# A change to a kernel

A Trainium2 kernel in raw Bass. Each change is traced through the code before it is run; then its result is given, and at the end why.

## The inputs

From the reference program:

~~~python
D_MODEL = 1024
BATCH = 1
SEQ = 128
DEPTH = 2
DEC_BATCH = 1
DEC_SEQ = 512
PAST_LEN = 256
GRID_W = 64
N_MIXERS = 2
N_GLA_LAYERS = (DEPTH + 1) // 2
N_DIFF_LAYERS = DEPTH // 2
GLA_HEADS = 4
GLA_DK = D_MODEL // 2 // GLA_HEADS
GLA_DV = D_MODEL // GLA_HEADS
GLA_HK = GLA_HEADS * GLA_DK
GLA_HV = GLA_HEADS * GLA_DV
GLA_RANK = 16
GLA_TAU = 16.0
GLA_CHUNK = 64
DIFF_HEADS = 8
DIFF_DH = D_MODEL // DIFF_HEADS // 2
DIFF_DV = 2 * DIFF_DH
ROPE_THETA = 10000.0
Q_BLOCK = 128
D_FF = (((8 * D_MODEL + 2) // 3 + 255) // 256) * 256
EPS = 1e-6
kernel_name = 'hybrid_gla_diffattn_diffusion_step'
_drawn_inputs = setup_inputs
def setup_inputs(seed: int = 0) -> dict:
    key = jax.random.key(seed)
    ks = iter(jax.random.split(key, 40))
    f32 = jnp.float32
    def nrm(shape, scale):
        return jax.random.normal(next(ks), shape, f32) * scale
    D = D_MODEL
    NG, ND = N_GLA_LAYERS, N_DIFF_LAYERS
    return {
        'x_prompt': nrm((BATCH, SEQ, D), 1.0),
        'x_sample': nrm((DEC_BATCH, DEC_SEQ, D), 1.0),
        'state_gla_fwd': nrm((DEC_BATCH, NG, GLA_HEADS, GLA_DK, GLA_DV), 1.0),
        'state_gla_bwd': nrm((DEC_BATCH, NG, GLA_HEADS, GLA_DK, GLA_DV), 1.0),
        'cache_diff_k': nrm((DEC_BATCH, ND, PAST_LEN, DIFF_HEADS, 2, DIFF_DH), 1.0),
        'cache_diff_v': nrm((DEC_BATCH, ND, PAST_LEN, DIFF_HEADS, DIFF_DV), 1.0),
        'c': nrm((DEC_BATCH, D), 1.0),
        'c_ctx': nrm((D,), 1.0),
        'w_ada': nrm((DEPTH, D, 6 * D), 0.5 * D ** -0.5),
        'b_ada': nrm((DEPTH, 6 * D), 0.01),
        'g_mix_norm': 1.0 + nrm((DEPTH, D), 0.02),
        'g_ffn_norm': 1.0 + nrm((DEPTH, D), 0.02),
        'w_gla_in': nrm((NG, D, 2 * GLA_HK + 2 * GLA_HV), D ** -0.5),
        'w_gla_g1': nrm((NG, 2, D, GLA_RANK), D ** -0.5),
        'w_gla_g2': nrm((NG, 2, GLA_RANK, GLA_HK), GLA_RANK ** -0.5),
        'b_gla_g': nrm((NG, 2, GLA_HK), 0.1),
        'g_gla_head': 1.0 + nrm((NG, GLA_DV), 0.02),
        'w_gla_out': nrm((NG, GLA_HV, D), GLA_HV ** -0.5),
        'w_diff_qkv': nrm((ND, D, 3 * D), D ** -0.5),
        'lam_q': nrm((ND, 2, DIFF_DH), 0.1),
        'lam_k': nrm((ND, 2, DIFF_DH), 0.1),
        'g_diff_head': 1.0 + nrm((ND, DIFF_DV), 0.02),
        'w_diff_out': nrm((ND, DIFF_HEADS * DIFF_DV, D), (DIFF_HEADS * DIFF_DV) ** -0.5),
        'w_ffn_gate': nrm((DEPTH, D, D_FF), D ** -0.5),
        'w_ffn_up': nrm((DEPTH, D, D_FF), D ** -0.5),
        'w_ffn_down': nrm((DEPTH, D_FF, D), D_FF ** -0.5),
        'g_final': 1.0 + nrm((D,), 0.02),
    }
def setup_inputs(seed=0):
    import zlib
    import numpy as np
    out = dict(_drawn_inputs(seed))
    spreads = {}
    factors = {'state_gla_fwd': 8.0,
     'state_gla_bwd': 8.0,
     'g_ffn_norm': 7.358,
     'g_gla_head': 8.0,
     'lam_k': 7.208,
     'g_diff_head': 64.0,
     'g_final': 7.78,
     'cache_diff_k': 3.278}
    for name, (base, spread) in spreads.items():
        noise = np.random.default_rng([zlib.crc32(name.encode()), seed]).standard_normal(out[name].shape)
        drawn = base * np.exp(spread * noise) if base else spread * noise
        out[name] = __import__('jax').numpy.asarray(drawn.astype(out[name].dtype))
    for name, factor in factors.items():
        out[name] = (out[name] * factor).astype(out[name].dtype)
    return out
~~~

## The kernel

This version passes the check below. Parts that the changes do not touch are left out, as marked.

~~~python
import math
from contextlib import ExitStack
import concourse.bass as bass
from concourse import mybir
F32 = mybir.dt.float32
F32R = mybir.dt.float32r
ALU = mybir.AluOpType
ACT = mybir.ActivationFunctionType
AX_X = mybir.AxisListType.X
P = 128
D = 1024
KD = D // P
NS, NP = 512, 128
T = NS + NP
NT = T // P
TW = T + 4
HALF = T // 2
EPS = 1e-6
DEPTH = 2
GH, DK, DV = 4, 128, 256
RANK, TAU = 16, 16.0
CH = 64
NCH = T // CH
SCH = NS // CH
AH, DH = 8, 64
# ... lines 26 to 30 left out
FT = FF // P
HT = FT // 2
AB = 12
# ... lines 34 to 37 left out
FFN = [GLA_OUT + 4, 0]
FHALF = HT + 4
DIF_IN = FFN[0] + 2 * FHALF
# ... lines 41 to 43 left out
def head_unit(h, j):
    n = 3 * h + j
    return DIF_IN + n // 2, n % 2
def program(nc, x_prompt, x_sample, state_f, state_b, cache_k, cache_v, c, c_ctx, w_ada, b_ada, g_mix, g_ffn,
# ... lines 48 to 50 left out
    with ctx:
# ... lines 52 to 66 left out
        def sem(name):
            return ctx.enter_context(nc.semaphore(name))
        x = keep("x", [P, KD, T])
        h_at = cursor[0]
        h_hi = keep("h_hi", [P, KD, TW], F32R)
        h_lo = keep("h_lo", [P, KD, TW], F32R)
# ... lines 73 to 80 left out
        mods = keep("mods", [P, 2 * 48, 2])
# ... lines 82 to 93 left out
            def take(name, shape, dt=F32):
                t, here[0] = at(name, shape, dt, here[0])
                here[0] = (here[0] + 31) // 32 * 32
                return t
# ... lines 98 to 100 left out
        take = carve(0)
        o_buf = take("o_buf", [P, KD, T])
        take = carve(0)
# ... lines 104 to 106 left out
        take = carve(53 * KB)
# ... lines 108 to 110 left out
        take = carve(20 * KB)
        sq_acc = take("sq_acc", [P, T])
        sq = [take(f"sq{s}", [P, T]) for s in range(2)]
        var = take("var", [P, T])
        rstd = take("rstd", [P, T])
# ... lines 116 to 120 left out
        take = carve(0)
# ... lines 122 to 125 left out
        take = carve(20 * KB)
# ... lines 127 to 151 left out
        take = carve(20 * KB)
# ... lines 153 to 156 left out
        take = carve(43 * KB)
# ... lines 158 to 161 left out
        vv = [take(f"vv{s}", [P, KT, P]) for s in range(2)]
        q_f, k_f, v_f = take("q_f", [P, T]), take("k_f", [P, T]), take("v_f", [P, T])
        wt = [take(f"wt{s}", [P, SK // P, 2 * P]) for s in range(2)]
# ... lines 165 to 170 stand in the diff
            return at(name, shape, dt, unit_at + 4 * (KD + skip) * P)[0]
        k_past, k_new = behind(raw_at[0], "k_past", [P, 2, P]), behind(raw_at[0], "k_new", [P, P], skip=2)
        lam_in = behind(hi_at[0], "lam_in", [P, 2, 2 * DH])
        wtp = behind(hi_at[1], "wtp", [P, P])
        take = carve(0)
        y_tok = take("y_tok", [P, NT, D])
        take = carve(43 * KB)
        y_t = [take(f"y_t{s}", [P, T]) for s in range(2)]
        acc = [psum(f"acc{s}", [P, 2, 512]) for s in range(2)]
# ... lines 180 to 186 left out
        hi_ready, lo_ready = sem("hi_ready"), sem("lo_ready")
        unit_mm = sem("unit_mm")
        acc_free = [sem(f"acc_free{s}") for s in range(2)]
# ... lines 190 to 195 left out
        gain_ready = sem("gain_ready")
# ... lines 197 to 203 left out
        ss_mm, var_ready, ln_ready, y0_ready, newton = (sem("ss_mm"), sem("var_ready"), sem("ln_ready"),
                                                        sem("y0_ready"), sem("newton"))
        h_read, sh_hi, sh_lo, silu_ready, hidf_ready = (sem("h_read"), sem("sh_hi"), sem("sh_lo"), sem("silu_ready"),
                                                        sem("hidf_ready"))
        xn_ready, hf_ready, hh_ready, h_ready = sem("xn_ready"), sem("hf_ready"), sem("hh_ready"), sem("h_ready")
# ... lines 209 to 217 left out
        o_sq, on_step, on_act, o_scaled = sem("o_sq"), sem("on_step"), sem("on_act"), sem("o_scaled")
        buf_mm = [sem(f"buf_mm{b}") for b in range(3)]
        buf_free = [sem(f"buf_free{b}") for b in range(3)]
# ... lines 221 to 226 stand in the diff
        mx_done = [[sem(f"mx_done{q}{m}") for m in range(2)] for q in range(NS // P)]
        mxp_done = sem("mxp_done")
        rc_step, t_ready, w_ready = ([sem(f"{n}{q}") for q in range(NT)] for n in ("rc_step", "t_ready", "w_ready"))
        os_ready, ob_ready = sem("os_ready"), sem("ob_ready")
# ... lines 231 to 240 stand in the diff
            return w.rearrange("(k p) n -> p k n", p=P)[:, 0:kt, col]
        w_in0, w_out0, w_qkv0, w_dout0 = w_in[0], w_out[0], w_qkv[0], w_dout[0]
# ... lines 243 to 297 left out
        def buf_of(h, name):
            return turn_no[name, h] % NB
        def count_of(h, name):
            return turn_no[name, h] // NB
        def live(h):
            return 0 <= h < AH
        ADA_TAIL = 16
        ADA_FFN = 17
        ADA_UP = [{3: 18, 6: 19}, {0: 20, 4: 21}]
        ADA_NORM2 = 22
# ... lines 308 to 320 left out
        def _(sp):
# ... lines 322 to 338 left out
            def first_block_rows(half, i):
                for j in range(2):
                    k = 2 * i + j
                    src = w_ada[0, k * P:(k + 1) * P, 0:4 * 512].rearrange("p (v h n) -> p v h n", v=2, h=2)
# ... lines 343 to 372 left out
            def ffn(layer):
                for half in range(2):
# ... lines 375 to 379 left out
                    with sp.Fori(0, KD // 2) as i:
                        for s in range(2):
                            load(first + HT + i, s, cols(down, bass.ds(i * 2 * P + s * P, P), HT), HT)
            out_pairs(GLA_OUT, w_out0)
            ffn(0)
            def head_load(h, j):
                if h < AH:
                    load(*head_unit(h, j), cols(w_qkv0, slice(j * D + h * P, j * D + (h + 1) * P)))
# ... lines 388 to 395 stand in the diff
                        .then_inc(rot_in[c], 16)
            for j in range(3):
                head_load(0, j)
            for h in range(AH):
# ... lines 400 to 407 left out
            sp.wait_ge(v_out, 16 * AH)
            sp.wait_ge(k_out, 16 * AH)
            ffn(1)
            for k in range(KD):
                sp.wait_ge(y_copied, 2 * k + 2)
                sp.dma_start(y_sample[0].rearrange("(t p) d -> p t d", p=P)[:, :, k * P:(k + 1) * P],
                             y_tok[:, 0:NS // P, k * P:(k + 1) * P]).then_inc(y_out, 16)
                sp.dma_start(y_prompt[0][:, k * P:(k + 1) * P], y_tok[:, NS // P, k * P:(k + 1) * P])\
                    .then_inc(y_out, 16)
            sp.wait_ge(y_out, 16 * 2 * KD)
        @block.gpsimd
        def _(pool):
            def ada_block(b):
                layer = b // AB
                wl = w_ada[layer].rearrange("(k p) n -> p k n", p=P)
                for q in range(4):
                    pool.wait_ge(ada_mm, 4 * b + (q - 3 if b > 4 else 0))
                    pool.dma_start(a_raw[q][:, :, :], wl[:, 2 * q:2 * q + 2, bass.ds(b % AB * 512, 512)])\
                        .then_inc(a_in[q], 16)
# ... lines 427 to 483 left out
            pool.wait_ge(v_out, 16 * AH)
            pool.wait_ge(k_out, 16 * AH)
# ... lines 486 to 488 left out
        def _(pe):
            def tile_products(slot, k, kt, hi, lo, out=None, more=0):
                out = acc[slot] if out is None else out
                for n, (w, a) in enumerate(((w_hi, hi), (w_hi, lo), (w_lo, hi))):
                    for s in range(2):
                        mm = pe.matmul(out[:, s, 0:HALF + s * more], w[slot][:, k * P:(k + 1) * P],
                                       a(k)[:, s * HALF:(s + 1) * HALF + s * more],
                                       start=(k == 0 and n == 0), stop=(k == kt - 1 and n == 2))
                return mm
            def gemm(pair, slot, kt, hi, lo, gaps={}, arrive=None, more=0, passed=False):
                pe.wait_ge(lo_ready, unit(pair, slot) + 1)
                if not (isinstance(pair, int) and pair == 0):
                    pe.wait_ge(acc_free[slot], pair)
                for k in range(kt):
                    if arrive:
                        arrive(k)
                    mm = tile_products(slot, k, kt, hi, lo, more=more)
                    if k == kt - 1:
# ... lines 507 to 524 stand in the diff
                return h_hi[:, k, :]
            def h_lo_k(k):
                return h_lo[:, k, :]
# ... lines 528 to 537 left out
            def ada_block(b):
                if ada_group(b)[0] == b:
                    pe.wait_ge(ada_mod, b)
                ada_sums(b, misc).then_inc(ada_mm, 4)
            def ada_turn(b):
                if not ada_ends(b):
                    return
                pe.wait_ge(ada_row, b + 1 - ADA_GLA)
                pe.wait_ge(pick_ready, 1)
                ada_columns(b, misc)
# ... lines 548 to 565 left out
            def sum_squares(n):
                pe.wait_ge(sq_added, added_before(n + 1))
                parts = (sq_acc,) if n in LATE else (sq_acc, sq[(KD - 1) % 2])
                for part, squares in enumerate(parts):
                    if part:
                        pe.wait_ge(sq_ready, KD * n)
                    for s in range(2):
                        mm = pe.matmul(work2[:, s, 0:HALF], ones[:, :], squares[:, s * HALF:(s + 1) * HALF],
                                       start=(part == 0), stop=(part == len(parts) - 1))
                mm.then_inc(ss_mm, 1)
# ... lines 576 to 694 left out
            def gla_unit(h, u, a, b):
                if not gla_live(h) or (h == 0 and u == 0):
                    return
                pair, slot = 3 * h + u // 2, u % 2
# ... lines 699 to 791 left out
            def projection(first, l, begun=False):
                def one(i, peel, last=False):
                    def arrive(k):
                        pe.wait_ge(ol_ready, KD * l + k + 1)
# ... lines 796 to 802 left out
            def ffn(layer, n, beside=None, blocks=({}, {})):
                for half in range(2):
# ... lines 805 to 808 left out
                    if half == 0:
                        pe.wait_ge(sh_lo, LATE[n] + 1)
                        up(0, ({6: [lambda: sum_squares(n)]},
                               {2: [lambda: ada_block(beside)], 6: [lambda: ada_turn(beside)]} if beside else {}),
                           lambda k: pe.wait_ge(h_ready, KD * n + k + 1))
# ... lines 814 to 820 left out
                    def down(i, peel):
                        def arrive(k):
                            pe.wait_ge(hidl_ready, HT * (2 * layer + half) + k + 1)
                        for slot in range(2):
                            gemm(first + HT + i, slot, HT, lambda k: hid_hi[:, k, :], lambda k: hid_lo[:, k, :], {},
                                 arrive if peel and slot == 0 else None)
# ... lines 827 to 843 stand in the diff
                    pe.wait_ge(acc_free[1], DIF_IN + 1)
                return bufs[b]
            def unit_steps(h, j, a, b):
                if h == AH:
# ... lines 848 to 852 left out
                pair, slot = head_unit(h, j)
                if a == 0:
                    pe.wait_ge(lo_ready, unit(pair, slot) + 1)
                    if h == 0:
                        pe.wait_ge(acc_free[0], pair)
                    elif slot == 0:
                        pe.wait_ge(acc_free[1], pair)
# ... lines 860 to 866 stand in the diff
                if a == 0:
                    pe.wait_ge(lo_ready, unit(DIF_OUT, slot) + 1)
                    pe.wait_ge(acc_free[1 - slot], DIF_OUT)
# ... lines 870 to 872 left out
                for k in range(a, b):
                    pe.wait_ge(ol_ready, KD + k + 1)
                    mm = tile_products(slot, k, KD, h_hi_k, h_lo_k)
                    if k == KD - 1:
                        mm.then_inc(unit_mm, 1)
            def turn(h, name, tiles):
                out = begin(h, name)
                for t, tile in enumerate(tiles):
                    mm = pe.transpose(out[:, t * P:(t + 1) * P], tile, ident[:, :])
                mm.then_inc(buf_mm[buf_of(h, name)], 1)
# ... lines 883 to 896 stand in the diff
                pe.wait_ge(qs_lo, h + 1)
                pe.wait_ge(ks_lo, h + 1)
                pe.wait_ge(kc_lo, h + 1)
            def map_products(h, outs, cols, keys, names=None):
                for n, (qq, kk) in enumerate(((q_hi, kk_hi), (q_hi, kk_lo), (q_lo, kk_hi))):
                    for m in range(2):
                        rows = slice(m * DH, (m + 1) * DH)
                        mm = pe.matmul(outs[m], qq[h % 2][rows, cols], kk[h % 2][rows, keys], start=(n == 0), stop=(n == 2))
                        if names and n == 2:
                            mm.then_inc(buf_mm[buf_of(h, names[m])], 1)
# ... lines 907 to 949 left out
            def o_squares_sum(h):
# ... lines 951 to 957 left out
                mm.then_inc(buf_mm[buf_of(h, "SS")], 1)
            def period(p):
# ... lines 960 to 978 left out
                w_turn(p, 2)
                unit_steps(p + 1, 2, 5, 8)
# ... lines 981 to 987 stand in the diff
            out_steps(1, 0, KD - 1)
            ada_block(ADA_LAST)
            out_steps(0, KD - 1, KD)
            ada_turn(ADA_LAST)
            out_steps(1, KD - 1, KD)
            projection(DIF_OUT, 1, begun=True)
# ... lines 994 to 1004 left out
        def _(act):
            def split_hi(pair, slot, kt=KD):
                act.wait_ge(raw_in[slot], 16 * (pair + 1))
                if not (isinstance(pair, int) and pair == 0):
                    act.wait_ge(unit_mm, unit(pair, slot) - 1)
                act.activation(w_hi[slot][:, 0:kt * P], w_raw[slot][:, 0:kt * P], ACT.Copy).then_inc(hi_ready, 1)
            def squares(n, k, avail):
# ... lines 1012 to 1015 left out
                    act.activation(sq_acc[:, :], x[:, k, :], ACT.Square).then_inc(sq_ready, 1)
                else:
# ... lines 1018 to 1026 stand in the diff
                act.activation(y, y, ACT.Exp, scale=-0.5).then_inc(y0_ready, 1)
            def modulate(n, a=0, b=KD):
                l, part = n // 2, n % 2
# ... lines 1030 to 1043 stand in the diff
                    return
                act.wait_ge(ada_mm, 4 * b + 4)
                act.activation(a_row[:, :], misc, ACT.Copy).then_inc(ada_row, b + 1 - ada_group(b)[0])
# ... lines 1047 to 1070 left out
            def gate_read(h, d):
# ... lines 1072 to 1077 left out
                src = gla_buf(h, f"Z{d}").rearrange("p (s n) -> p s n", s=2)[:, :, 0:HALF]
                act.activation(za[d][:, :].rearrange("p (s n) -> p s n", s=2), src, ACT.Identity,
                               bias=vecs[:, bias_col(h, d)]).then_inc(gla_freed(h, f"Z{d}")[0], 1)
# ... lines 1081 to 1203 left out
                r_read(p, 1)
            for p in range(-1, GH + 1):
                gla_period(p)
# ... lines 1207 to 1218 stand in the diff
                def square(k):
                    squares(n, k, lambda: act.wait_ge(acc_free[k % 2], first + k // 2 + 1))
                last = KD // 2 - 1
                for i in range(last):
                    if not (begun and i == 0):
                        split_hi(first + i, 1)
                    split_hi(first + i + 1, 0)
                    square(2 * i)
                    square(2 * i + 1)
                split_hi(first + last, 1)
                act.wait_ge(gain_ready, 2 * (n + 1))
                sh = n // 2 * 48 + 24
# ... lines 1231 to 1239 stand in the diff
                for half in range(2):
                    first = FFN[layer] + half * FHALF
                    done = HT * (2 * layer + half)
                    def up(i, last, before=None, after=None):
# ... lines 1244 to 1248 left out
                        act.wait_ge(acc_free[0], first + i + 1)
# ... lines 1250 to 1253 left out
                        act.activation(hid_hi[:, bass.ds(i, 1), :].rearrange("p a n -> p (a n)"), hid_f[:, :],
                                       ACT.Copy).then_inc(hidh_ready, 1)
# ... lines 1256 to 1259 left out
                    if half == 0:
                        def root():
                            act.wait_ge(var_ready, n)
                            act.activation(rstd[:, :], var[:, :], ACT.Ln).then_inc(ln_ready, 1)
                        def power():
                            act.wait_ge(ln_ready, m + 1)
                            act.activation(rstd[:, :], rstd[:, :], ACT.Exp, scale=-0.5).then_inc(y0_ready, 1)
# ... lines 1267 to 1276 left out
                    def down(i, last):
                        split_hi(first + HT + i, 1, HT)
                        if last:
                            if half == 0:
                                split_hi(first + HT + i + 1, 0)
                            else:
# ... lines 1283 to 1301 stand in the diff
                act.wait_ge(buf_mm[buf_of(h, name)], count_of(h, name) + 1)
                return bufs[buf_of(h, name)]
            def free(op, h, name):
                op.then_inc(buf_free[buf_of(h, name)], 1)
            def unit_hi(h, j):
                if 2 <= 3 * h + j <= 3 * AH + 1:
                    split_hi(*head_unit(h, j))
            def unit_read(h, j):
# ... lines 1310 to 1327 stand in the diff
                out = done(h, "VT")
                if h > 1:
                    act.wait_ge(buf_mm[buf_of(h - 2, "O1")], count_of(h - 2, "O1") + 1)
                    act.wait_ge(v_out, 16 * (h - 1))
                free(act.activation(vv[h % 2][:, 2:, :].rearrange("p t n -> p (t n)"), out[:, 0:T], ACT.Copy), h, "VT")
            def past_hi(h):
# ... lines 1334 to 1336 left out
                act.activation(kk_hi[h % 2][:, 0:PAST], out[:, 0:PAST], ACT.Copy).then_inc(kc_hi, 1)
            def q_hi_part(h):
# ... lines 1339 to 1341 left out
                act.activation(q_hi[h % 2][:, :], q_f[:, :], ACT.Copy).then_inc(qs_hi, 1)
            def k_hi_part(h):
# ... lines 1344 to 1346 left out
                act.activation(kk_hi[h % 2][:, PAST:], k_f[:, :], ACT.Copy).then_inc(ks_hi, 1)
            def exps(h, q, m):
# ... lines 1349 to 1357 left out
                free(act.activation((w_map, p1)[m][q % 2][:, :], bufs[buf_of(h, name)][:, 0:SK], ACT.Exp,
                                    bias=stat[:, q, m:m + 1], scale=-1.0, accum_out=stat[:, q, 4 + m:5 + m]), h, name)
            def prompt_exps(h):
# ... lines 1361 to 1366 left out
                for m in range(2):
                    op = act.activation((w_mapp, p1p)[m][:, :], buf2[buf_of(h, "SP")][:, m, 0:P], ACT.Exp,
                                        bias=stat[:, 4, m:m + 1], scale=-1.0, accum_out=stat[:, 4, 4 + m:5 + m])
# ... lines 1370 to 1462 left out
            for p in range(-1, AH + 1):
                period(p)
            for k in range(KD - 2, KD):
                o_hi(k)
# ... lines 1467 to 1473 stand in the diff
                               acc[k % 2][:, 0, :].rearrange("p (t n) -> p t n", n=P), ACT.Copy).then_inc(y_copied, 1)
                act.activation(y_tok[:, NS // P, k * P:(k + 1) * P], acc[k % 2][:, 1, 0:P], ACT.Copy)\
                    .then_inc(y_copied, 1)
        @block.vector
        def _(dve):
            def split_lo(pair, slot, kt=KD):
                dve.wait_ge(hi_ready, unit(pair, slot) + 1)
                dve.tensor_tensor(w_lo[slot][:, 0:kt * P], w_raw[slot][:, 0:kt * P],
                                  w_hi[slot][:, 0:kt * P].bitcast(F32), ALU.subtract).then_inc(lo_ready, 1)
            def add_squares(n, k):
                if k == 0 or (k == KD - 1 and n not in LATE):
                    return
                dve.wait_ge(sq_ready, KD * (n - 1) + k + 1)
                if not (n == 1 and k == 1):
                    dve.wait_ge(sq_added, added_before(n) + k - 1)
                dve.tensor_tensor(sq_acc[:, :], sq_acc[:, :], sq[k % 2][:, :], ALU.add).then_inc(sq_added, 1)
            def variance(n, v):
                dve.wait_ge(ss_mm, n)
                dve.tensor_scalar(v.rearrange("p (s n) -> p s n", s=2), work2[:, :, 0:HALF], 1.0 / D, EPS,
                                  ALU.mult, ALU.add).then_inc(var_ready, 1)
            def newton_step(m, v, y, t):
                dve.wait_ge(y0_ready, m + 1)
                dve.scalar_tensor_tensor(out=t, in0=y, scalar=-0.5, in1=y, op0=ALU.mult, op1=ALU.mult)\
                    .then_inc(newton, 1)
                dve.wait_ge(newton, 3 * m + 1)
                dve.tensor_tensor(t, t, v, ALU.mult).then_inc(newton, 1)
                dve.wait_ge(newton, 3 * m + 2)
                dve.scalar_tensor_tensor(out=y, in0=t, scalar=1.5, in1=y, op0=ALU.add, op1=ALU.mult)\
                    .then_inc(newton, 1)
            def mods_ready(blocks):
                dve.wait_ge(ada_mod, blocks)
            def gains(n, a=0, b=KD):
                l, part = n // 2, n % 2
                sc = l * 48 + (3 * part + 1) * 8
                g0 = (G_MIX, G_FFN)[part] + l * KD
                mods_ready(AB * l + (4, 10)[part] - (2 if b < KD else 0))
                for v in range(2):
                    dve.scalar_tensor_tensor(out=gain[:, n, v, a:b], in0=mods[:, sc + a:sc + b, v], scalar=1.0,
                                             in1=vecs[:, g0 + a:g0 + b], op0=ALU.add, op1=ALU.mult)\
                        .then_inc(gain_ready if b == KD else gain_first, 1)
            def x_norm(n, m, k):
                if n == 0:
                    dve.wait_ge(inv_mm, 1)
# ... lines 1517 to 1534 stand in the diff
                lo, hi = ada_group(b)
                n = hi + 1 - lo
                dve.wait_ge(ada_t, hi + 1)
                src = gla_buf(GH - 1, "AT") if b == ADA_TAIL else misc
                dve.tensor_tensor(mods[:, 4 * lo:4 * hi + 4, :].rearrange("p (b j) v -> p b j v", j=4),
                                  src[:, 0:8 * n].rearrange("p (j b v) -> p b j v", j=4, v=2),
# ... lines 1541 to 1547 left out
            for k in range(KD):
                dve.wait_ge(x_tr, k + 1)
                dve.tensor_copy(x[:, k, :], acc[k % 2][:, :, :].rearrange("p b n -> p (b n)")[:, 0:T]).then_inc(x_ready, 1)
# ... lines 1551 to 1557 left out
            dve.tensor_scalar(v5, small[:, 40:40 + NT], 1.0 / D, EPS, ALU.mult, ALU.add).then_inc(tok_step, 1)
# ... lines 1559 to 1609 left out
            def scan(h, d):
# ... lines 1611 to 1615 left out
                src, dst = (za[d][:, :], zb[d][:, :]) if d == 0 else (za[d][:, ::-1], zb[d][:, ::-1])
# ... lines 1617 to 1627 left out
            def k_decayed(h, d):
# ... lines 1629 to 1635 left out
                last = za[d][:, :].rearrange("p (n c) -> p n c", c=CH)[:, :, CH - 1 if d == 0 else 0]
# ... lines 1637 to 1646 left out
            def masked(h, d):
# ... lines 1648 to 1655 left out
                dst = attn if d == 0 else zb[1]
# ... lines 1657 to 1676 left out
            def states(h, name):
# ... lines 1678 to 1687 left out
                src = gla_buf(h, name)
# ... lines 1689 to 1699 left out
            def o_copy(h, part):
# ... lines 1701 to 1707 left out
                src = gla_buf(h, name)
# ... lines 1709 to 1806 left out
            def add_to_x(pair, slot, k, part):
                dve.wait_ge(unit_mm, unit(pair, slot) + 1)
                g = part * 8 + k
                one = bass.ds(g, 1) if not isinstance(g, int) else slice(g, g + 1)
                xk = x[:, k, :] if isinstance(k, int) else x[:, bass.ds(k, 1), :].rearrange("p a n -> p (a n)")
                for half, lo, hi, v in ((0, 0, HALF, 0), (1, HALF, NS, 0), (1, NS, T, 1)):
                    op = dve.scalar_tensor_tensor(out=xk[:, lo:hi],
                                                  in0=acc[slot][:, half, lo - half * HALF:hi - half * HALF],
                                                  scalar=mods[:, one, v], in1=xk[:, lo:hi],
                                                  op0=ALU.mult, op1=ALU.add)
                op.then_inc(acc_free[slot], 1)
            def scaled_lo(n, k):
                dve.wait_ge(hh_ready, KD * n + k + 1)
                for a, b, v in ((0, NS, 0), (NS, T, 1)):
                    op = dve.scalar_tensor_tensor(out=h_lo[:, k, a:b], in0=x[:, k, a:b], scalar=gain[:, n, v, k:k + 1],
                                                  in1=h_hi[:, k, a:b].bitcast(F32), op0=ALU.mult, op1=ALU.subtract)
                op.then_inc(h_ready, 1)
            def projection(first, l, n, beside=None, begun=False):
# ... lines 1825 to 1827 left out
                last = KD // 2 - 1
# ... lines 1829 to 1853 left out
            def ffn(layer, n, m, last_split, beside=None, blocks=({}, {})):
                for half in range(2):
# ... lines 1856 to 1872 left out
                    def finish(i):
# ... lines 1874 to 1881 left out
                        dst = hid_lo[:, bass.ds(i, 1), :].rearrange("p a n -> p (a n)")
                        up_part = hid_hi[:, bass.ds(i, 1), :].rearrange("p a n -> p (a n)").bitcast(F32)
                        dve.tensor_tensor(dst, hid_f[:, :], up_part, ALU.subtract).then_inc(hidl_ready, 1)
# ... lines 1885 to 1894 left out
                    if blocks[half]:
                        for i in range(1 - half, HT - 1):
                            up(i, False, blocks[half].get(i))
                    else:
                        with dve.Fori(1 - half, HT - 1) as i:
                            up(i, False)
# ... lines 1901 to 1906 stand in the diff
                            split_lo(first + HT + i + 1, 0, HT)
                        elif half == 0:
                            split_lo(first + HT + i + 1, 0)
# ... lines 1910 to 1927 stand in the diff
                dve.tensor_scalar(sin_t[rows, :], sin_t[rows, :], -1.0, None, ALU.mult).then_inc(sin_ready, 1)
            dve.tensor_tensor(lam_in[:, 0, :], lam_in[:, 0, :], lam_in[:, 1, :], ALU.mult).then_inc(lam_step, 1)
# ... lines 1930 to 1932 left out
            dve.tensor_scalar(small[:, 36:37], vecs[:, G_DH:G_DH + 1], 1.0 - LAM_INIT, None, ALU.mult)\
                .then_inc(lam_step, 1)
            dve.wait_ge(lam_step, 4)
            dve.scalar_tensor_tensor(out=lam_neg[:, :], in0=small[:, 35:36], scalar=LAM_INIT, in1=small[:, 34:35],
                                     op0=ALU.subtract, op1=ALU.subtract).then_inc(lam_ready, 1)
            dve.wait_ge(lam_ready, 1)
            g_dif = small[:, 36:37]
            def done(h, name):
                dve.wait_ge(buf_mm[buf_of(h, name)], count_of(h, name) + 1)
                return bufs[buf_of(h, name)]
            def free(op, h, name):
                op.then_inc(buf_free[buf_of(h, name)], 1)
# ... lines 1945 to 1955 stand in the diff
                    return
                dve.wait_ge(rot_in[c], 64 * (h + 1))
                if h == 0:
                    dve.wait_ge(sin_ready, 2)
                dve.tensor_tensor(rotated[c][:, :], rotated[c][:, :], sin_t[:, :], ALU.mult).then_inc(rope_step[c], 1)
# ... lines 1961 to 1966 left out
            def q_lo_part(h):
# ... lines 1968 to 1970 left out
                dve.tensor_tensor(q_lo[h % 2][:, :], q_f[:, :], q_hi[h % 2][:, :].bitcast(F32), ALU.subtract)\
                    .then_inc(qs_lo, 1)
            def k_lo_part(h):
# ... lines 1974 to 1976 left out
                dve.tensor_tensor(kk_lo[h % 2][:, PAST:], k_f[:, :], kk_hi[h % 2][:, PAST:].bitcast(F32), ALU.subtract)\
                    .then_inc(ks_lo, 1)
# ... lines 1979 to 1991 left out
                free(dve.tensor_copy(k_new[:, :], out[:, PAST:PAST + P]), h, "KC")
# ... lines 1993 to 2028 left out
            def o_scale(h):
# ... lines 2030 to 2032 left out
                dve.scalar_tensor_tensor(out=o_buf[:, h, :], in0=o_f[:, :], scalar=g_dif, in1=o_inv[:, :],
                                         op0=ALU.mult, op1=ALU.mult).then_inc(ob_ready, 1)
# ... lines 2035 to 2041 left out
            def period(p):
# ... lines 2043 to 2054 left out
                norms(p, 4)
                combine(p, 0)
                unit_lo(p + 1, 1)
# ... lines 2058 to 2063 stand in the diff
                unit_lo(p + 1, 2)
# ... lines 2065 to 2070 stand in the diff
                rope_sin(p + 1, 0)
                last_o_lo(p, 3)
                rope_cos(p + 1, 0)
# ... lines 2074 to 2077 left out
                rope_cos(p + 1, 1)
                combine(p, 3)
                rope_sin(p + 1, 1)
# ... lines 2081 to 2086 stand in the diff
                o_lo(k)
            ada_mods(ADA_LAST)
            projection(DIF_OUT, 1, 3, begun=True)
            ffn(1, 3, 2 + AH, lambda: None)
            variance(4, var[:, :])
            newton_step(3 + AH, var[:, :], rstd[:, :], sq[0][:, :])
            dve.wait_ge(newton, 3 * (3 + AH) + 3)
            for k in range(KD):
                if k >= 2:
                    dve.wait_ge(y_mm, k - 1)
                dve.scalar_tensor_tensor(out=y_t[k % 2][:, :], in0=x[:, k, :], scalar=vecs[:, G_FIN + k:G_FIN + k + 1],
                                         in1=rstd[:, :], op0=ALU.mult, op1=ALU.mult).then_inc(y_ready, 1)
# ... lines 2099 to 2109 left out
    half = DH // 2
# ... lines 2111 to 2135 left out
~~~

## The check

Each version is built for the chip and then run in the instruction-level simulator with its race detector on. The run must end, and the outputs must be finite and agree with the reference within bounds. A version can fail by a data race, a semaphore race, a deadlock, NaN or inf, wrong values, a read of memory that it has not written, or a refusal by the build. The simulator fills memory that was never written with NaN and refuses most reads of bytes that still belong to an earlier tile.

## Change 1, to the kernel above

~~~diff
--- before.py
+++ after.py
@@ -165,6 +165,7 @@
         w_mapp, p1p = take("w_mapp", [P, P]), take("p1p", [P, P])
         stat = take("stat", [P, NT, 10])
         cos_t, sin_t = take("cos_t", [P, NS]), take("sin_t", [P, NS])
+        rstd_a, shift_a = take("rstd_a", [P, T]), take("shift_a", [P, 3, 2])
         rotated = [at(f"rotated{c}", [P, NS], F32, a_raw_at + 4 * NS * c)[0] for c in range(2)]
         roped = [at(f"roped{c}", [P, NS], F32, a_raw_at + 4 * NS * (2 + c))[0] for c in range(2)]
         def behind(unit_at, name, shape, dt=F32, skip=0):
@@ -221,6 +222,7 @@
         dif_in, lam_step, lam_ready, sin_ready = sem("dif_in"), sem("lam_step"), sem("lam_ready"), sem("sin_ready")
         kp_in, vp_in = sem("kp_in"), [sem(f"vp_in{s}") for s in range(2)]
         rot_in = [sem(f"rot_in{c}") for c in range(2)]
+        qkv_set = sem("qkv_set")
         rope_step = [sem(f"rope_step{c}") for c in range(2)]
         qs_hi, qs_lo, ks_hi, ks_lo, kc_hi = sem("qs_hi"), sem("qs_lo"), sem("ks_hi"), sem("ks_lo"), sem("kc_hi")
         kc_lo, v_out, k_out = sem("kc_lo"), sem("v_out"), sem("k_out")
@@ -231,10 +233,9 @@
         y_ready, y_mm, y_copied, y_out = sem("y_ready"), sem("y_mm"), sem("y_copied"), sem("y_out")
         def unit(pair, slot):
             return 2 * pair + slot
-        WHOLE = {0: 0, 2: 1}
-        LATE = {1: 0, 3: 1}
+        LATE = {1: 0, 2: 1, 3: 2}
         def added_before(n):
-            return sum(KD - 1 if m in LATE else KD - 2 for m in range(1, n))
+            return (KD - 1) * (n - 1)
         def a_first(half, i):
             return a_right[i] if half else a_left[:, 2 * i:2 * i + 2, :, :]
         def cols(w, col, kt=KD):
@@ -388,8 +389,7 @@
                 elif j < 2:
                     load(DIF_OUT, j, cols(w_dout0, slice(j * P, (j + 1) * P)))
             def rotation(h, c):
-                pair, slot = head_unit(h, c)
-                sp.wait_ge(acc_free[slot], pair + 1)
+                sp.wait_ge(qkv_set, 3 * h + c + 1)
                 src = (q_f, k_f)[c]
                 for g in range(4):
                     sp.dma_start(rotated[c][g * 32:(g + 1) * 32, :], src[(g ^ 1) * 32:((g ^ 1) + 1) * 32, 0:NS])\
@@ -507,18 +507,6 @@
                         mm.then_inc(unit_mm, 1)
                     elif passed:
                         mm.then_inc(h_read, 1)
-                    for f in gaps.get(k, ()):
-                        f()
-            def gemm_both(pair, arrive, gaps={}):
-                pe.wait_ge(lo_ready, unit(pair, 1) + 1)
-                for slot in range(2):
-                    pe.wait_ge(acc_free[slot], pair)
-                for k in range(KD):
-                    arrive(k)
-                    for slot in range(2):
-                        mm = tile_products(slot, k, KD, h_hi_k, h_lo_k)
-                        if k == KD - 1:
-                            mm.then_inc(unit_mm, 1)
                     for f in gaps.get(k, ()):
                         f()
             def h_hi_k(k):
@@ -827,17 +815,14 @@
                     down(0, True)
                     with pe.Fori(1, KD // 2) as i:
                         down(i, False)
-            def ada_whole(b):
-                ada_block(b)
-                ada_turn(b)
             projection(GLA_OUT, 0, begun=True)
             ffn(0, 1, ADA_FFN, ADA_UP)
-            sum_squares(2)
-            ada_whole(ADA_NORM2)
             def begin(h, name):
                 b, n = buf_of(h, name), count_of(h, name)
                 if n:
                     pe.wait_ge(buf_free[b], n)
+                elif b == 0:
+                    pe.wait_ge(var_ready, 2)
                 elif b == 1:
                     pe.wait_ge(ada_mod, ADA_NORM2 + 1)
                 elif b == 2:
@@ -860,7 +845,7 @@
                     else:
                         pe.wait_ge(acc_free[0], pair + 1)
                 for k in range(a, b):
-                    mm = tile_products(slot, k, KD, h_hi_k, h_lo_k, acc[0])
+                    mm = tile_products(slot, k, KD, h_hi_k, h_lo_k, acc[0], 2)
                     if k == KD - 1:
                         mm.then_inc(unit_mm, 1)
             def out_steps(slot, a, b):
@@ -883,14 +868,12 @@
             def v_turn(h):
                 if not live(h):
                     return
-                pair, slot = head_unit(h, 2)
-                pe.wait_ge(acc_free[slot], pair + 1)
+                pe.wait_ge(qkv_set, 3 * h + 3)
                 turn(h, "VT", [v_f[:, t * P:(t + 1) * P] for t in range(NT)])
             def k_turn(h):
                 if not live(h):
                     return
-                pair, slot = head_unit(h, 1)
-                pe.wait_ge(acc_free[slot], pair + 1)
+                pe.wait_ge(qkv_set, 3 * h + 2)
                 pe.wait_ge(kp_in, 16 * (h + 1))
                 turn(h, "KC", [k_past[:, t, :] for t in range(2)] + [k_f[:, NS:T]])
             def operands_ready(h):
@@ -981,7 +964,11 @@
                 w_turn(p, 3)
                 k_turn(p + 1)
                 values(p, 0)
-            gemm_both(DIF_IN, lambda k: pe.wait_ge(h_ready, KD * 2 + k + 1))
+            pe.wait_ge(sh_lo, LATE[2] + 1)
+            gemm(DIF_IN, 0, KD, h_hi_k, h_lo_k,
+                 {5: [lambda: sum_squares(2)], 6: [lambda: ada_block(ADA_NORM2)]},
+                 lambda k: pe.wait_ge(h_ready, KD * 2 + k + 1), 2)
+            gemm(DIF_IN, 1, KD, h_hi_k, h_lo_k, {4: [lambda: ada_turn(ADA_NORM2)]}, None, 2)
             for p in range(-1, AH + 1):
                 period(p)
             out_steps(0, KD - 2, KD - 1)
@@ -1018,9 +1005,9 @@
                     if k >= 3:
                         act.wait_ge(sq_added, added_before(n) + k - 2)
                     act.activation(sq[k % 2][:, :], x[:, k, :], ACT.Square).then_inc(sq_ready, 1)
-            def norm_inv_sqrt(m, n):
+            def norm_inv_sqrt(m, n, y):
                 act.wait_ge(var_ready, n)
-                inv_sqrt(m, var[:, :], rstd[:, :])
+                inv_sqrt(m, var[:, :], y)
             def inv_sqrt(m, v, y):
                 act.activation(y, v, ACT.Ln).then_inc(ln_ready, 1)
                 act.wait_ge(ln_ready, m + 1)
@@ -1030,14 +1017,14 @@
                 act.wait_ge(*((gain_first, 2) if n == 0 and a == 0 else (gain_ready, 2 * (n + 1))))
                 for k in range(a, b):
                     sh = l * 48 + (3 * part) * 8 + k
-                    act.wait_ge(xn_ready, KD * WHOLE[n] + k + 1)
+                    act.wait_ge(xn_ready, k + 1)
                     if k >= 2:
                         act.wait_ge(h_ready, KD * n + k - 1)
                     act.activation(h_f[k % 2][:, 0:NS], x_n[k % 2][:, 0:NS], ACT.Identity,
                                    bias=mods[:, sh, 0:1], scale=gain[:, n, 0, k:k + 1]).then_inc(hf_ready, 1)
                     act.activation(h_f[k % 2][:, NS:T], x_n[k % 2][:, NS:T], ACT.Identity,
                                    bias=mods[:, sh, 1:2], scale=gain[:, n, 1, k:k + 1]).then_inc(hf_ready, 1)
-                    act.wait_ge(hf_ready, 2 * (KD * WHOLE[n] + k + 1))
+                    act.wait_ge(hf_ready, 2 * (k + 1))
                     act.activation(h_hi[:, k, 0:T], h_f[k % 2][:, :], ACT.Copy).then_inc(hh_ready, 1)
             def ada_rows(b):
                 if not ada_ends(b):
@@ -1207,12 +1194,7 @@
             first_o_hi(KD - 2)
             first_o_hi(KD - 1)
             def scaled_hi(n, k, first):
-                last = KD // 2 - 1
                 act.wait_ge(acc_free[k % 2], first + k // 2 + 1)
-                if k < KD - 1:
-                    act.wait_ge(h_read, (KD - 1) * LATE[n] + k + 1)
-                else:
-                    act.wait_ge(unit_mm, unit(first + last, 1) + 1)
                 act.activation(h_hi[:, k, 0:NS], x[:, k, 0:NS], ACT.Copy, scale=gain[:, n, 0, k:k + 1])
                 act.activation(h_hi[:, k, NS:T], x[:, k, NS:T], ACT.Copy, scale=gain[:, n, 1, k:k + 1]).then_inc(hh_ready, 1)
             def projection(first, n, begun=False):
@@ -1231,9 +1213,11 @@
                 act.activation(h_hi[:, :, T:T + 2], mods[:, sh:sh + KD, :], ACT.Copy).then_inc(sh_hi, 1)
                 split_hi(first + last + 1, 0)
                 for k in range(KD - 1):
+                    act.wait_ge(h_read, (KD - 1) * (n // 2) + k + 1)
                     scaled_hi(n, k, first)
                 square(KD - 2)
                 split_hi(first + last + 1, 1)
+                act.wait_ge(unit_mm, unit(first + last, 1) + 1)
                 scaled_hi(n, KD - 1, first)
                 square(KD - 1)
             def ffn(layer, n, m, last_split, beside=None, blocks=({}, {})):
@@ -1283,19 +1267,24 @@
                                 last_split()
                         else:
                             split_hi(first + HT + i + 1, 0, HT)
+                    if layer == 0 and half == 1:
+                        act.wait_ge(gain_ready, 2 * (n + 2))
+                        act.wait_ge(unit_mm, unit(first + HT - 1, 1) + 1)
+                        act.activation(h_hi[:, :, T:T + 2], mods[:, 48:48 + KD, :], ACT.Copy).then_inc(sh_hi, 1)
                     for i in range(KD // 2):
                         down(i, i == KD // 2 - 1)
                         if half == 1:
                             for s in range(2):
                                 k = 2 * i + s
+                                if layer == 0:
+                                    if k == KD - 1:
+                                        split_hi(DIF_IN, 1)
+                                    scaled_hi(n + 1, k, first + HT)
                                 squares(n + 1, k, lambda: act.wait_ge(acc_free[s], first + HT + i + 1))
-                if layer == 0:
-                    split_hi(DIF_IN, 1)
             projection(GLA_OUT, 1, True)
             ffn(0, 1, 0, lambda: split_hi(DIF_IN, 0), ADA_FFN, ADA_UP)
-            norm_inv_sqrt(1, 2)
+            norm_inv_sqrt(1, 2, rstd_a[:, :])
             ada_rows(ADA_NORM2)
-            modulate(2)
             act.wait_ge(lam_step, 3)
             act.activation(small[:, 34:36], small[:, 32:34], ACT.Exp).then_inc(lam_step, 1)
             def done(h, name):
@@ -1310,18 +1299,12 @@
                 if not live(h):
                     return
                 pair, slot = head_unit(h, j)
-                act.wait_ge(unit_mm, unit(pair, slot) + 1)
-                if h:
-                    if j == 0:
-                        act.wait_ge(qs_lo, h)
-                    elif j == 1:
-                        act.wait_ge(ks_lo, h)
-                        act.wait_ge(buf_mm[buf_of(h - 1, "KC")], count_of(h - 1, "KC") + 1)
-                    else:
-                        act.wait_ge(buf_mm[buf_of(h - 1, "VT")], count_of(h - 1, "VT") + 1)
-                dst, src = (q_f, k_f, v_f)[j], acc[1 if h == 0 and j == 1 else 0]
-                act.activation(dst[:, :].rearrange("p (s n) -> p s n", s=2), src[:, :, 0:HALF], ACT.Copy,
-                               scale=-DH ** -0.5 if j == 0 else 1.0).then_inc(acc_free[slot], 1)
+                act.wait_ge(acc_free[slot], pair + 1)
+                dst = (q_f, k_f, v_f)[j]
+                for a, b, v in ((0, NS, 0), (NS, T, 1)):
+                    op = act.activation(dst[:, a:b], dst[:, a:b], ACT.Identity, bias=shift_a[:, j, v:v + 1],
+                                        scale=-DH ** -0.5 if j == 0 else 1.0)
+                op.then_inc(qkv_set, 1)
             def v_copy(h):
                 if not live(h):
                     return
@@ -1467,7 +1450,7 @@
             ada_rows(ADA_LAST)
             projection(DIF_OUT, 3, True)
             ffn(1, 3, 2 + AH, lambda: None)
-            norm_inv_sqrt(3 + AH, 4)
+            norm_inv_sqrt(3 + AH, 4, rstd[:, :])
             for k in range(KD):
                 act.wait_ge(y_mm, k + 1)
                 act.activation(y_tok[:, 0:NS // P, k * P:(k + 1) * P],
@@ -1517,18 +1500,12 @@
                 else:
                     dve.wait_ge(newton, 3 * m + 3)
                 if k >= 2:
-                    dve.wait_ge(hf_ready, 2 * (KD * WHOLE[n] + k - 1))
+                    dve.wait_ge(hf_ready, 2 * (k - 1))
                 dve.tensor_tensor(x_n[k % 2][:, :], x[:, k, :], rstd[:, :] if n else work_t, ALU.mult).then_inc(xn_ready, 1)
             def h_low(n, k):
                 dve.wait_ge(hh_ready, KD * n + k + 1)
                 dve.tensor_tensor(h_lo[:, k, 0:T], h_f[k % 2][:, :], h_hi[:, k, 0:T].bitcast(F32), ALU.subtract)\
                     .then_inc(h_ready, 1)
-            def modulate(n, m, begun=0):
-                for k in range(KD + 1):
-                    if begun <= k < KD:
-                        x_norm(n, m, k)
-                    if k >= 1:
-                        h_low(n, k - 1)
             def ada_mods(b):
                 if not ada_ends(b):
                     return
@@ -1901,6 +1878,11 @@
                     up(HT - 1, True)
                     if half == 0:
                         mods_ready(AB * layer + 12)
+                    elif layer == 0:
+                        gains(n + 1)
+                        dve.wait_ge(sh_hi, LATE[n + 1] + 1)
+                        dve.tensor_tensor(h_lo[:, :, T:T + 2], mods[:, 48:48 + KD, :], h_hi[:, :, T:T + 2].bitcast(F32),
+                                          ALU.subtract).then_inc(sh_lo, 1)
                     for i in range(KD // 2):
                         split_lo(first + HT + i, 1, HT)
                         if i < KD // 2 - 1:
@@ -1910,18 +1892,19 @@
                         else:
                             last_split()
                         for s in range(2):
-                            add_to_x(first + HT + i, s, 2 * i + s, layer * 6 + 5)
+                            k = 2 * i + s
+                            add_to_x(first + HT + i, s, k, layer * 6 + 5)
                             if half == 1:
-                                add_squares(n + 1, 2 * i + s)
-                if layer == 0:
-                    split_lo(DIF_IN, 1)
+                                if layer == 0:
+                                    if k == KD - 1:
+                                        split_lo(DIF_IN, 1)
+                                    scaled_lo(n + 1, k)
+                                add_squares(n + 1, k)
             projection(GLA_OUT, 0, 1, ADA_TAIL, begun=True)
             ffn(0, 1, 0, lambda: split_lo(DIF_IN, 0), ADA_FFN, ADA_UP)
             variance(2, var[:, :])
-            newton_step(1, var[:, :], rstd[:, :], sq[0][:, :])
+            newton_step(1, var[:, :], rstd_a[:, :], sq[0][:, :])
             ada_mods(ADA_NORM2)
-            gains(2)
-            modulate(2, 1)
             dve.wait_ge(dif_in, 16 * 4)
             for m in range(2):
                 rows = slice(m * DH, m * DH + DH // 2)
@@ -1945,11 +1928,28 @@
             def unit_lo(h, j):
                 if 2 <= 3 * h + j <= 3 * AH + 1:
                     split_lo(*head_unit(h, j))
+            def unit_scaled(h, j):
+                if not live(h):
+                    return
+                pair, slot = head_unit(h, j)
+                dve.wait_ge(unit_mm, unit(pair, slot) + 1)
+                if h == 0:
+                    dve.wait_ge(newton, 3 * 1 + 3)
+                elif j == 0:
+                    dve.wait_ge(qs_lo, h)
+                elif j == 1:
+                    dve.wait_ge(ks_lo, h)
+                    dve.wait_ge(buf_mm[buf_of(h - 1, "KC")], count_of(h - 1, "KC") + 1)
+                else:
+                    dve.wait_ge(buf_mm[buf_of(h - 1, "VT")], count_of(h - 1, "VT") + 1)
+                dst, src = (q_f, k_f, v_f)[j], acc[1 if h == 0 and j == 1 else 0]
+                dve.tensor_scalar(shift_a[:, j, :], src[:, 1, HALF:HALF + 2], -DH ** -0.5 if j == 0 else 1.0, None, ALU.mult)
+                dve.tensor_tensor(dst[:, :].rearrange("p (s n) -> p s n", s=2), src[:, :, 0:HALF],
+                                  rstd_a[:, :].rearrange("p (s n) -> p s n", s=2), ALU.mult).then_inc(acc_free[slot], 1)
             def rope_cos(h, c):
                 if not live(h):
                     return
-                pair, slot = head_unit(h, c)
-                dve.wait_ge(acc_free[slot], pair + 1)
+                dve.wait_ge(qkv_set, 3 * h + c + 1)
                 dve.tensor_tensor(roped[c][:, :], (q_f, k_f)[c][:, 0:NS], cos_t[:, :], ALU.mult).then_inc(rope_step[c], 1)
             def rope_sin(h, c):
                 if not live(h):
@@ -2058,6 +2058,7 @@
                 last_o_lo(p, 1)
                 combine(p, 4)
                 norms(p, 1)
+                unit_scaled(p + 1, 0)
                 maxima(p, 2, 0)
                 maxima(p, 2, 1)
                 o_newton(p - 1)
@@ -2065,6 +2066,7 @@
                 last_o_lo(p, 2)
                 norms(p, 2)
                 combine(p, 1)
+                unit_scaled(p + 1, 1)
                 maxima(p, 3, 1)
                 maxima(p, 3, 0)
                 combine(p, 2)
@@ -2081,6 +2083,7 @@
                 o_scale(p - 1)
                 q_lo_part(p + 1)
                 rope_add(p + 1, 1)
+                unit_scaled(p + 1, 2)
             for p in range(-1, AH + 1):
                 period(p)
             for k in range(KD - 2, KD):
~~~

### Trace

1. Hunks, in the diff's order.
   - `rstd_a` [P,T] and `shift_a` [P,3,2] are carved in the 43 KB region.
   - A semaphore `qkv_set` is new.
   - `WHOLE` goes, `LATE` becomes {1:0, 2:1, 3:2}, and `added_before(n)` becomes `(KD - 1) * (n - 1)`.
   - SP `rotation` waits on `qkv_set`.
   - `gemm_both` and `ada_whole` go. `begin` gains a wait for buffer 0, and the unit products get 2 more columns.
   - `v_turn` and `k_turn` wait on `qkv_set`. DIF_IN becomes two `gemm` calls with `sum_squares(2)` and block ADA_NORM2 inside.
   - ACT: `norm_inv_sqrt` takes y; `scaled_hi` loses its `h_read` waits, which move to `projection`; ffn layer 0 half 1 writes shift columns and calls `scaled_hi(2, k)`; `modulate(2)` goes; `unit_read` works in place on q_f, k_f and v_f.
   - DVE: ffn layer 0 half 1 computes `gains(2)`, the low shift columns and `scaled_lo(2, k)`. `unit_scaled` is new, with three calls in `period`.

2. Shapes of the extra columns. `tile_products(..., acc[0], 2)` passes more=2 after out, and the `gemm` calls pass 2 after `arrive`; both match their parameter lists. For s=1 the slice is 320:642 of TW = 644, and the output is `[:, 1, 0:322]`, within 512 fp32 in one bank. `unit_scaled` reads `src[:, 1, 320:322]`, exactly those columns.

3. Who writes h_hi[:, :, 640:642] before PE reads it? ACT writes it from `mods[:, 48:56, :]` after `gain_ready` >= 2*(1+2) = 6 and after `unit_mm` has passed the last up unit of half 1. Visible `gains` calls with b == KD give 2 per n, so 6 follows `gains(2)`, which waits `ada_mod` >= 12+4 = 16. Mods 48 to 55 are blocks 12 and 13, so they are present. DVE then waits `sh_hi` >= LATE[2]+1 = 2 and increments `sh_lo`; PE waits `sh_lo` >= 2. The columns are ordered, and all up products that read the old h have finished.

4. Can ACT and DVE block each other in the down loop? At k=0 ACT waits `acc_free[0]` >= first+HT+1, which DVE's `add_to_x` gives before its `scaled_lo(2,0)`. That waits `hh_ready` >= 17, given by `scaled_hi(2,0)`. At k=7 both engines split DIF_IN slot 1 before the scaling; ACT's split waits `unit_mm` >= unit(DIF_IN, 0), meaning all ffn units are done. No later PE work is needed, so the loop advances.

5. `h_read`: the old term (KD-1)*LATE[n] gave 0 for n=1 and 7 for n=3. The new (KD-1)*(n//2) gives 0 and 7, so the count agrees despite LATE[3] now being 2. Any use of LATE in left-out lines cannot be checked.

6. `shift_a` is written by a `tensor_scalar` without an increment, then `tensor_tensor` increments `acc_free[slot]`, on which ACT waits. Does that cover the first write? The PSUM page calls the VectorE queue strict FIFO, so the later completion stands behind the earlier instruction. Overwriting for head h waits `qs_lo`, `ks_lo` plus KC, or VT of head h-1, all of which follow `qkv_set`, hence follow ACT's read. As operands, two tensor inputs with one in PSUM respect the PSUM page's limit of one PSUM tensor input per VectorE instruction, and `shift_a[:, j, v:v+1]` is a [P,1] bias.

7. `rstd_a` is read at h == 0 after `newton` >= 3*1+3 = 6, the last step of `newton_step(1, ...)`. Its first write is ACT's Ln after `var_ready` >= 2. Before that, `sum_squares(2)` uses work2, and `begin` for buffer 0 waits `var_ready` >= 2, so that bank's reader is done.

8. Now the count of `sq_added`. The only printed increments are in `add_squares`, which returns for `k == 0 or (k == KD - 1 and n not in LATE)`. By n:
   - n=1 is in LATE: k = 1..7, 7 increments, total 7.
   - n=2 is now in LATE: 7, total 14.
   - n=3 is in LATE: 7, total 21.
   - n=4 is not in LATE: k = 1..6, 6 increments, total 27.

   The n=4 calls come from `ffn(1, 3, ...)` with n+1 = 4, half 1.

9. What waits for these? ACT's `sq_added` >= added_before(n)+k-2 and DVE's >= added_before(n)+k-1 use added_before(4) = 7*3 = 21, which is right. For n=2, `sum_squares(2)` waits added_before(3) = 14, also right; for n=3, added_before(4) = 21, right.

   For n=4, `pe.wait_ge(sq_added, added_before(n + 1))` asks added_before(5) = 7*4 = 28. Only 27 can arrive. Does an allowance exist? The old formula summed m = 1..4 as 7+6+7+6 = 26, and the old increments were 7+6+7+6 = 26: exact, so no other increment made up a difference. The new closed form charges KD-1 for n=4, though 4 is not in LATE and its last square is summed through `sq[(KD - 1) % 2]`, as `parts` shows.

10. Is `sum_squares(4)` really issued? PE's last lines are left out. Printed evidence: DVE calls `variance(4, var)`, which does `dve.wait_ge(ss_mm, 4)`, and the only printed increment of `ss_mm` is at the end of `sum_squares`. ffn issues n=1 and n=3, and the DIF_IN gap issues n=2, which makes 3. A fourth must come from the tail, and the two-part branch for n not in LATE now serves n=4 alone. PE then waits at 28 with the counter at 27; DVE waits `ss_mm`; ACT waits `var_ready` >= 4; SP waits `y_copied`. Nothing advances.

11. Remaining places. `unit_scaled(p+1, 0)` needs `unit_mm` of a unit that PE runs in period p, and PE's next unit waits the `acc_free` it gives. The interleaving with the left-out parts of `period` cannot be run fully, but a block there would also be a hang. `rotation`, `rope_cos`, `v_turn` and `k_turn` wait `qkv_set` at 3h+1, 3h+2 or 3h+3, matching three increments per head in the order j = 0, 1, 2, if the left-out calls keep that order. The added space is about 2.6 KB per partition, and the total cannot be formed.

12. Weighing. The shift columns, the delayed scale and the reuse of the q, k and v buffers close on printed waits. The final norm's wait for 28 against 27 increments is met on every schedule and stops the output stage. No data race or wrong operand was found before it. The forecast is a hang at the last sum of squares, with some uncertainty from the left-out PE tail.

Verdict before the run: it deadlocks (chance of passing: 4 in 100).

### Result

The version deadlocked.

~~~text
DeadlockException: Deadlock detected!
simulate(): machine quiescent with 64 timeline(s) still parked — deadlock:
  core 0 I-11827: parked on SemWait { wait: SyncWait { sync_type: semaphore, id: 147, ant_name: Some("var_ready"), wait_mode: sem_ge_imm, wait_value: Some(4), wait_reg: None }, receive_overhead_ns: 8 }
  core 0 I-14523: parked on SemWait { wait: SyncWait { sync_type: semaphore, id: 146, ant_name: Some("ss_mm"), wait_mode: sem_ge_imm, wait_value: Some(4), wait_reg: None }, receive_overhead_ns: 7 }
[cut]
~~~

## Trying a fix

Step 9 found it: `sum_squares(4)` waits `sq_added` >= added_before(5) = 28, while `add_squares` gives 27. The message fits step 10: `ss_mm` and `var_ready` are both parked at 4; the rest is cut. The closed form must again drop one add for n = 4.

~~~diff
--- before.py
+++ after.py
@@ -236,5 +236,5 @@
         LATE = {1: 0, 2: 1, 3: 2}
         def added_before(n):
-            return (KD - 1) * (n - 1)
+            return sum(KD - 1 if m in LATE else KD - 2 for m in range(1, n))
         def a_first(half, i):
             return a_right[i] if half else a_left[:, 2 * i:2 * i + 2, :, :]
~~~

The sum gives 7, 14 and 21 before n = 2, 3 and 4, as the closed form does, and 27 for added_before(5), the number of increments that arrive. Earlier waits keep their values, so only the tail changes. The run already reached the last norm, so hangs before it are unlikely. Wrong values, or a race that the deadlock report kept from showing, remain the risk. No space or count is added. Chance of passing: 88 in 100.

The patched version passed the check.

The pass confirms that 27 is the right threshold for the last sum of squares and shows that the check finds no second fault behind the hang; the patched version was not run on a chip. The patch cures the fault: it asks for the increments that are made, adds no order and gives up no part of the change beyond the closed form. The printed lines show no other place to mend.

## Why change 1 failed

The rule comes from the code's own counts: a threshold may not exceed the increments that can arrive. Before the change, `added_before` tested `m in LATE`, as the early return in `add_squares` does, so it wanted 26 of 26 increments. A chip would be harmed too: the Trainium skill, in "Debugging Trainium Hangs", lists unsatisfiable semaphore waits as a cause (not run on a chip).

The trace in hindsight. The forecast was right. Steps 8 and 9 decided it, and their counts hold when recounted.

Step 10 inferred the call of `sum_squares(4)` from `variance(4, ...)`, because PE's tail is left out. The two parked waits fit it, and the pass of the patched version, where `variance(4, ...)` gets its fourth `ss_mm` increment, bears it out.

Step 11 left open the interleaving of `unit_scaled` with the left-out parts of `period`, the order of the `qkv_set` increments and the space. The pass of the patched version, which alters only the formula, settles these for the simulator, and with them step 5's doubt about left-out uses of `LATE`.

To carry over. When a sum over cases is replaced by a closed form for a semaphore threshold, count the increments for each case up to the largest argument used, here `added_before(5)`, including the case that stays outside the table.
